# A change to a kernel

A Trainium2 kernel in raw Bass. Each change is traced through the code before it is run; then its result is given, and at the end why.

## The inputs

From the reference program:

~~~python
D_MODEL = 1024
BATCH = 1
SEQ = 512
DEPTH = 2
HEAD_DIM = 64
HEADS_A = 8
VDIM_A = 2 * HEAD_DIM
WIDTH_A = HEADS_A * VDIM_A
DILATED_GROUPS = ((128, 1), (512, 4), (2048, 16))
N_GROUPS_B = 3
HEADS_PER_GROUP_B = 4
HEADS_B = N_GROUPS_B * HEADS_PER_GROUP_B
WIDTH_B = HEADS_PER_GROUP_B * HEAD_DIM
D_FF = 4 * D_MODEL
ROPE_THETA = 500000.0
ROT_FRACTION = 4
Q_BLOCK = 128
EPS = 1e-6
NEG_INF = -1e30
Q_A_COLS = HEADS_A * 2 * HEAD_DIM
K_A_COLS = HEADS_A * 2 * HEAD_DIM
V_A_COLS = HEADS_A * VDIM_A
QKV_B_COLS = HEADS_B * HEAD_DIM
GATE_COLS = 2 * D_MODEL
IN_COLS = Q_A_COLS + K_A_COLS + V_A_COLS + 3 * QKV_B_COLS + GATE_COLS
IN_SPLITS = (
    Q_A_COLS,
    Q_A_COLS + K_A_COLS,
    Q_A_COLS + K_A_COLS + V_A_COLS,
    Q_A_COLS + K_A_COLS + V_A_COLS + QKV_B_COLS,
    Q_A_COLS + K_A_COLS + V_A_COLS + 2 * QKV_B_COLS,
    Q_A_COLS + K_A_COLS + V_A_COLS + 3 * QKV_B_COLS,
)
DEPTH_2 = 1
GRID_W = 64
CTX_LEN = 256
N_MOD = 6
MLA_HEADS = 4
MLA_NOPE = 128
def setup_inputs(seed=0):
    out = dict(first_inputs(seed))
    for name, value in second_inputs(seed + 1).items():
        if name != "x":
            out[name + "_2"] = value
    return out
def setup_inputs(seed=0):
    import zlib
    import numpy as np
    out = dict(_drawn_inputs(seed))
    spreads = {}
    factors = {'norm_mix_g': 8.0,
     'norm_mlp_g': 2.691,
     'qk_gain_a': 8.0,
     'lambda_a': 8.0,
     'subln_g_a': 8.0,
     'qk_gain_b': 8.0,
     'gate_bias': 8.0,
     'ctx_2': 6.885,
     'c_ctx_2': 3.566,
     'b_ada_2': 8.0,
     'g_norm1_2': 32.764,
     'g_cq_2': 47.748,
     'w_uq_2': 4.277,
     'g_ckv_2': 56.733,
     'g_qn_2': 42.21,
     'g_kn_2': 45.189,
     'conv_qk_2': 21.878,
     'b_igate_2': 64.0,
     'b_fgate_2': 4.682,
     'g_mlstm_2': 64.0,
     'g_norm2_2': 64.0}
    for name, (base, spread) in spreads.items():
        noise = np.random.default_rng([zlib.crc32(name.encode()), seed]).standard_normal(out[name].shape)
        drawn = base * np.exp(spread * noise) if base else spread * noise
        out[name] = __import__('jax').numpy.asarray(drawn.astype(out[name].dtype))
    for name, factor in factors.items():
        out[name] = (out[name] * factor).astype(out[name].dtype)
    return out
~~~

## The kernel

This version passes the check below. Parts that the changes do not touch are left out, as marked.

~~~python
from contextlib import ExitStack, contextmanager
import numpy as np
import concourse.bass as bass
from concourse import mybir
F32 = mybir.dt.float32
F32R = mybir.dt.float32r
I32 = mybir.dt.int32
U32 = mybir.dt.uint32
BF16 = mybir.dt.bfloat16
ACT = mybir.ActivationFunctionType
ALU = mybir.AluOpType
X = mybir.AxisListType.X
P = 128
D = 1024
KB = D // P
T = 512
TB = T // P
CTX = 256
TA = CTX + T
# ... lines 20 to 22 left out
FF = 4096
FB = FF // P
# ... lines 25 to 27 left out
BANK = 512
# ... lines 29 to 43 left out
PEER_HEADS = 8
# ... lines 45 to 66 left out
        sems = [ctx.enter_context(nc.semaphore(n)) for n in names]
# ... lines 68 to 72 left out
def bank(ps, i, n=BANK):
    return ps[:, i * BANK:i * BANK + n]
def refine(step, dve, y, sums, scale, work):
    step(dve.tensor_tensor(work, y, y, ALU.mult))
    step(dve.scalar_tensor_tensor(work, sums, EPS / scale, work, ALU.add, ALU.mult))
    step(dve.tensor_scalar(work, work, -0.5 * scale, 1.5, ALU.mult, ALU.add))
    step(dve.tensor_tensor(y, y, work, ALU.mult))
# ... lines 80 to 83 left out
A_FIRST, B_FIRST = 24, 88
A_STEPS, B_STEPS = HEADS_A * TB, 4 * TB
RAWS, SLOTS_W = 3, 5
GATE_UNIT, WB_UNIT, WA_UNIT, OUT_UNIT = 48, 64, 72, 80
GATE_TILE, WB_TILE, WA_TILE, OUT_TILE, TILES = 48, 64, 66, 74, 82
# ... lines 89 to 117 left out
    def at(name, offset, *shape, dt=F32):
        return nc.alloc_sbuf_tensor_at(name, [P, *shape], dt, offset=base + offset)
    K = 1024
    V = Named()
    V.raw = at("mix_raw", 32 * K, RAWS, D)
    V.w = at("mix_w", 44 * K, 2, SLOTS_W, D, dt=F32R)
    V.oa = at("mix_oa", 84 * K, KB, T)
    V.y = [at("mix_y_high", 84 * K, KB, T, dt=F32R), at("mix_y_low", 156 * K, KB, T, dt=F32R)]
    V.aq, V.ak, V.av, V.bq, V.bk, V.bv = ([at(f"mix_{n}{i}", (100 + 24 * i + o) * K, *shape) for i in range(2)]
                                          for n, o, shape in (("aq", 0, (4, T)), ("ak", 8, (4, T)), ("av", 16, (TB, T)),
                                                              ("bq", 0, (3, T)), ("bk", 6, (3, T)),
                                                              ("bv", 12, (TB, 3 * P))))
    V.mask = at("mix_mask", 118 * K, TB, W_B, dt=BF16)
    gates = [at("mix_gate0", 100 * K, 9, T), at("mix_gate1", 142 * K, 3, T), at("mix_gate2", 124 * K, 4, T)]
    V.gate = [gates[0][:, m] for m in range(9)] + [gates[1][:, m] for m in range(3)] + [gates[2][:, m] for m in range(4)]
    V.ob = at("mix_ob", 148 * K, 2, 2, T, dt=F32R)
    V.pa, V.wa, V.waT = at("mix_pa", 156 * K, 2, 2, T), at("mix_wa", 164 * K, 2, T), at("mix_waT", 168 * K, 2, T)
    V.sb, V.pb, V.pbT = at("mix_sb", 156 * K, 2, W_B), at("mix_pb", 162 * K, 2, W_B), at("mix_pbT", 168 * K, 2, W_B)
    V.sq = at("mix_sq", 174 * K, T)
    V.qn = at("mix_qn", 176 * K, 2, T)
    V.o = at("mix_o", 180 * K, 2, TB, P)
# ... lines 139 to 142 left out
    V.small = {}
    for name, n in names:
        V.small[name] = at(f"mix_{name}", spot, n)
        spot += (4 * n + 31) // 32 * 32
    return V
def mix_stage(nc, M, V, d, layer):
    s = V.small
    names = ([f"raw_here{n}" for n in range(RAWS)] +
# ... lines 151 to 166 stand in the diff
        def width(i):
            return 3 * P * 2 if 24 <= i < GATE_TILE else D
# ... lines 169 to 180 left out
        def _(sp):
            for i in range(TILES):
# ... lines 183 to 193 left out
                sp.dma_start(V.raw[:, i % RAWS, 0:width(i)], src).then_inc(raw_here[i % RAWS], 16)
        @block.gpsimd
        def _(pool):
            for i in LATE:
                n = width(i)
# ... lines 199 to 204 stand in the diff
            qk_back = {}
            def group(u, k):
                kind, _, _, b = unit_kind(u)
                if k == 0 and u >= 2:
                    pe.wait_ge(freed[u % 2], u // 2)
# ... lines 210 to 381 left out
            for m in range(KB):
                u = OUT_UNIT + m
                pe.wait_ge(freed[u % 2], u // 2)
                i = OUT_TILE + m
                pe.wait_ge(*lo_count(i))
                for k in range(KB):
                    if m == 0:
                        pe.wait_ge(y_ready, k + 1)
                    for n, (x, y) in enumerate(PASSES):
# ... lines 391 to 400 stand in the diff
                was = i - SLOTS_W
                if was >= 0:
                    if was >= GATE_TILE:
                        act.wait_ge(unit_done, was + 1 if was < WB_TILE else (WB_UNIT + 4 * (was - WB_TILE) + 4
                                                                              if was < WA_TILE else was + 7))
# ... lines 406 to 409 left out
                act.copy(V.w[:, HI, i % SLOTS_W, 0:n], V.raw[:, i % RAWS, 0:n]).then_inc(hi_done, 1)
            def unit_first(u):
                kind, part, which, b = unit_kind(u)
                act.wait_ge(unit_done, u + 1)
                if kind == "G":
# ... lines 415 to 418 left out
                    act.activation(V.gate[which], proj(u), ACT.Identity,
                                   bias=M.gate_bias[:, (which + 8) % 16:(which + 8) % 16 + 1]).then_inc(freed[u % 2], 1)
# ... lines 421 to 442 left out
            def unit_back(u):
# ... lines 444 to 451 left out
                act.activation(dst[:, :, b * P:(b + 1) * P],
                               M.ps[:, SIX:SIX + n * P].rearrange("p (c t) -> p c t", c=n), ACT.Identity,
                               scale=gain).then_inc(turned_back, 1)
# ... lines 455 to 508 left out
            for j in range(HALVES + 1):
# ... lines 510 to 512 left out
                if not odd:
# ... lines 514 to 516 left out
                    if j >= A_FIRST + 12 and (j - A_FIRST - 12) % 8 == 0 and (j - A_FIRST - 12) // 8 < HEADS_A:
                        h = (j - A_FIRST - 12) // 8
                        act.wait_ge(o_turned, h + 1)
                        act.activation(V.oa[:, h], bank(M.ps, 6), ACT.Identity,
                                       scale=M.subln[:, 0:1]).then_inc(turned_back, 1)
# ... lines 522 to 559 left out
            for k in range(KB):
                act.copy(M.H[:, HI, k], V.oa[:, k]).then_inc(oa_high, 1)
            high(WB_TILE + SLOTS_W)
            for m in range(KB, 2 * KB):
                act.wait_ge(freed[m % 2], (GATE_UNIT + m) // 2 + 1)
                step(act.activation(V.gate[m], V.gate[m], ACT.Sigmoid))
                act.sem_inc(opened, 1)
            high(WB_TILE + 1 + SLOTS_W)
            for m in range(KB):
                high(WA_TILE + SLOTS_W + m)
                act.wait_ge(mixed, m + 1)
# ... lines 571 to 576 stand in the diff
            def low(i):
                if i in LATE:
                    return
                n = width(i)
                dve.wait_ge(hi_done, i + 1)
# ... lines 582 to 723 left out
            for m in range(KB):
# ... lines 725 to 730 left out
                if m >= 2:
                    dve.wait_ge(y_ready, m - 1)
                elif m == 0:
                    dve.wait_ge(qk_turned, qk_count(GATE_UNIT))
                dve.tensor_tensor(V.qn[:, m % 2], V.gate[KB + m], V.gate[m], ALU.add).then_inc(mixed, 1)
                dve.wait_ge(y_high, m + 1)
                dve.tensor_tensor(V.y[LO][:, m], V.qn[:, m % 2], V.y[HI][:, m], ALU.subtract).then_inc(y_ready, 1)
            for m in range(KB):
                u = OUT_UNIT + m
                dve.wait_ge(unit_done, u + 1)
                dve.scalar_tensor_tensor(M.x[:, m], proj(u), M.mod[:, 2 * KB + m, 0:1], M.x[:, m], ALU.mult,
# ... lines 742 to 751 stand in the diff
            block, squares, summed, root, scaled, high, ready, act_done, dve_done, sq_used):
        @block.scalar
# ... lines 754 to 765 stand in the diff
                act.activation(M.H[:, HI, k], tmp[:, k % 2], ACT.Identity, bias=shift_col[:, k:k + 1],
# ... lines 767 to 782 stand in the diff
                dve.tensor_tensor(tmp[:, k % 2], M.x[:, k], rstd[:, :], ALU.mult).then_inc(scaled, 1)
                dve.wait_ge(scaled, k + 1)
                step(dve.tensor_scalar(raw[:, k % 2], tmp[:, k % 2], M.gs[:, k:k + 1], shift_col[:, k:k + 1],
# ... lines 786 to 802 stand in the diff
                sp.dma_start(E.raw_u[:, j], u_tiles[first * G + g * G + j]).then_inc(u_here[j], 16)
            def next_u(g, j):
                sp.wait_ge(u_ready, g * G + (j + 1))
                load_u(g + 1, j)
# ... lines 807 to 812 stand in the diff
                next_u(g, 2)
# ... lines 814 to 817 left out
                sp.dma_start(E.raw_v, v_tiles[first + g + 1]).then_inc(v_here, 16)
            next_u(GROUPS - 2, 2)
            next_u(GROUPS - 2, 3)
            sp.wait_ge(v_ready, (GROUPS - 1) * G)
            sp.dma_start(E.raw_v, v_tiles[first + (GROUPS - 1)]).then_inc(v_here, 16)
        def side_tile(j):
            return side.tiles[:, j]
# ... lines 825 to 839 stand in the diff
            dve.wait_ge(side.rows_here, 16 * len(side.rows))
            dve.wait_ge(side.here[j], g * (KB // slots * 16) + 16 * (m // slots + 1))
            tile = side_tile(j)
            for c, cond in enumerate(side.conds):
                to = tile
                if c + 1 < len(side.conds):
                    to = side.product[:, :]
                step(dve.tensor_tensor_reduce(to, tile, cond, 1.0, 0.0, ALU.mult, ALU.add,
                                              accum_out=side.sums[:, c, m:m + 1]))
            dve.sem_inc(side_used, 1)
# ... lines 850 to 861 left out
        def downs(pe, g):
            pe.wait_ge(v_ready, g * G + G)
            pe.wait_ge(coef_ready, g * G + 2 * G)
            for m in range(KB):
# ... lines 866 to 870 left out
                last.then_inc(v_done, 1)
        @block.tensor
        def _(pe):
            pe.sem_inc(u_done, G)
            pe.sem_inc(v_done, KB)
            ups(pe, 0)
            with pe.Fori(0, GROUPS - 1) as g:
# ... lines 878 to 883 stand in the diff
            act.sem_inc(activated, G)
            def high_u(g, j):
                act.wait_ge(u_here[j], g * 16 + 16)
                act.wait_ge(u_done, g * G + (G - SLOTS + j + 1))
                step(act.copy(E.u[:, HI, j % SLOTS], E.raw_u[:, j]))
                act.sem_inc(u_high, 1)
            def high_down(g):
                act.wait_ge(v_done, g * KB + KB)
                for j in range(G):
                    act.wait_ge(scaled, g * G + (j + 1))
# ... lines 894 to 913 left out
            with act.Fori(0, GROUPS - 2) as g:
                high_down(g)
                activations(g + 1, True)
                step.again()
# ... lines 918 to 923 stand in the diff
            dve.sem_inc(added, 4)
            dve.sem_inc(coef_ready, G)
# ... lines 926 to 929 left out
            def low_down(g):
                for j in range(G):
                    dve.wait_ge(coef_high, g * G + (j + 1))
# ... lines 933 to 969 left out
def setup_stage(nc, M, d, base):
    def at(name, offset, *shape, dt=F32):
        return nc.alloc_sbuf_tensor_at(name, [P, *shape], dt, offset=base + 1024 * offset)
    SLOTS = 8
    SUMS = 48
    ring, rows, opened = at("set_ring", 0, SLOTS, D), at("set_rows", 32, 3, D), at("set_open", 44, 3, D)
# ... lines 976 to 1047 left out
    def col(name):
        at, n = COLS[name]
        return M.cols[:, at:at + n]
# ... lines 1051 to 1088 left out
def split_places(nc, ctx, name, slots):
    def split(part, *shape):
        return ctx.enter_context(nc.sbuf_tensor(f"{name}_{part}", [P, 2, *shape], F32R))
    E = Named()
    E.slots = slots
    E.h, E.u, E.v, E.coef = split("h", KB, T), split("u", slots, D), split("v", 4, D), split("coef", 4, T)
    return E
def mlp_places(nc, base):
    def at(name, offset, *shape, dt=F32):
        return nc.alloc_sbuf_tensor_at(name, [P, *shape], dt, offset=base + 1024 * offset)
    E = Named()
    E.slots = 2
    E.u, E.v, E.coef = (at("mlp_u", 32, 2, E.slots, D, dt=F32R), at("mlp_v", 48, 2, 4, D, dt=F32R),
                        at("mlp_coef", 80, 2, 4, T, dt=F32R))
    E.raw_u, E.raw_v, E.act = at("mlp_raw_u", 96, 4, D), at("mlp_raw_v", 112, 4, D), at("mlp_act", 128, 4, T)
# ... lines 1104 to 1109 stand in the diff
    lam.lam = M.lam
    def col(name):
        at, n = COLS[name]
        return M.cols[:, at:at + n]
    def mod(i):
        return M.mod[:, i * KB:(i + 1) * KB, 0]
# ... lines 1116 to 1127 stand in the diff
        else:
            side.w, side.first, side.rows = d["w_ada2"], 0, [M.cond_rows[1], M.cond_rows[2]]
        side.slots = 4
# ... lines 1131 to 1137 stand in the diff
    N = Named()
    N.H = at("h", 0, 2, KB, TA, dt=F32R)
    N.raw, N.w = at("raw", 48, 3, D), at("w", 60, 2, 3, D, dt=F32R)
    N.cq, N.ckv, N.krg = at("cq", 84, 2, T), at("ckv", 88, TA), at("krg", 91, TA)
    N.vx = at("vx", 94, AB, ML_HEADS, P + 1)
    N.og = at("og", 106.5, TB, T)
    N.w_krg, N.raw_krg = at("w_krg", 106.5, 2, KB, 80, dt=F32R), at("raw_krg", 111.5, KB, 80)
# ... lines 1145 to 1155 stand in the diff
    N.bias, N.cells = at("bias", 179, 2, 4, AB, AB), at("cells", 180.25, 2, 64)
    N.tot = at("tot", 180.875, AB)
    N.grow, N.starts = at("grow", 181, T), at("starts", 183, TA)
    N.cols, N.g_qn, N.gcol = at("cols", 186, NCOLS2), at("g_qn", 186.34375, 2), at("gcol", 186.375, 2)
    N.gs_c = at("gs_c", 186.40625, KB)
    N.qn, N.qr, N.kn, N.kr = at("qn", 0, 4, T), at("qr", 8, 4, T), at("kn", 16, 4, TA), at("kr", 28, 4, TA)
    N.vm = at("vm", 40, AB, MLA_HEADS, P)
    N.zero = at("zero", 124.5, P)
    N.a, N.am, N.e = at("a", 52, T), at("am", 54, T), at("e", 56, 2, T)
    N.part = at("part", 60, TB, P)
    N.sqn, N.sqr, N.sqkn, N.sqkr = at("sqn", 62, T), at("sqr", 64, T), at("sqkn", 66, TA), at("sqkr", 69, TA)
    N.hq, N.hk, N.wq, N.wk = at("hq", 72, T), at("hk", 74, TA), at("wq", 77, T), at("wk", 79, TA)
    N.mix = at("mix", 62, 2, KB, T, dt=F32R)
    N.w_mla = at("w_mla", 114.5, 2560)
    N.p, N.pT = at("p", 114.5, 2, TA), at("pT", 120.5, TA)
    N.mask, N.wt = at("mask", 135, 2, T), at("wt", 139, 2, T)
    N.hs = at("hs", 149, 2, TB, P)
    N.cos, N.sin, N.rot = at("cos", 158, TA), at("sin", 161, TA), at("rot", 164, P)
    N.out_raw = at("out_raw", 165, 3, D)
    N.em, N.den = at("em", 177, 2, TB, 4), at("den", 177.25, TB)
    N.ss, N.rs, N.rwork = at("ss", 177.5, TB), at("rs", 177.75, TB), at("rwork", 178, TB)
    N.peak, N.z, N.rz = at("peak", 178.25, 2), at("z", 178.5, 2), at("rz", 178.75, 1)
    N.out_w = [(at("out_hi0", 143, D, dt=F32R), at("out_lo0", 182, D, dt=F32R)),
               (at("out_hi1", 0, D, dt=F32R), at("out_lo1", 4, D, dt=F32R)),
               (at("out_hi2", 8, D, dt=F32R), at("out_lo2", 12, D, dt=F32R))]
    return N
COLUMN_TILES = 15
def columns_stage(nc, M, N, d):
# ... lines 1184 to 1186 left out
        at, n = COLS2[name]
        return N.cols[:, at:at + n]
    def mod(i, c):
        return M.mod[:, i * KB:(i + 1) * KB, c]
# ... lines 1191 to 1194 left out
    def two(first, rows=P):
        return M.ps[0:rows, first * BANK:(first + 2) * BANK].rearrange("p (h n) -> p h n", h=2)[:, :, 0:HALF]
# ... lines 1197 to 1208 stand in the diff
        raw_here = (raw_here0, raw_here1, raw_here2)
        def lo_count(j):
            if j == 3:
                return lo_dve, 1
# ... lines 1213 to 1226 stand in the diff
            for dst, src in ((N.gsel[0], d["gsel"][0]), (N.gsel[1], d["gsel"][1]), (N.gcol, d["gcol"]),
                             (N.starts, d["starts"])):
                sp.dma_start(dst[:, :], src).then_inc(second_here, 16)
            sp.dma_start(N.sel[:, :, :], d["sel"]).then_inc(sel_here, 16)
            for j in range(3, COLUMN_TILES):
                sp.wait_ge(*lo_count(j - 3))
                sp.dma_start(N.raw[:, j % 3], d["w_in2"][j]).then_inc(raw_here[j % 3], 16)
                if j == 7:
                    sp.wait_ge(h_ready, KB)
# ... lines 1236 to 1261 left out
        def _(pe):
# ... lines 1263 to 1266 left out
            def turned(tile, k, spans, stop_inc):
# ... lines 1268 to 1270 left out
                if stop_inc:
# ... lines 1272 to 1284 stand in the diff
                    if k == 0:
                        pe.wait_ge(*lo_count(j))
                    turned(j, k, [(CTX, T, j * BANK)] if j < 2 else both(2), k == KB - 1)
                if k == 0:
                    pe.wait_ge(lo_pool, 4)
# ... lines 1290 to 1379 left out
        def _(act):
            step = Steps(act, act_done)
            act.preload_act_table_set(LN_EXP)
            def high_tile(j):
                if j >= 3:
# ... lines 1385 to 1403 stand in the diff
                act.wait_ge(scaled, k + 1)
                step(act.activation(N.H[:, HI, k, 0:CTX], N.tmp[:, k % 2, 0:CTX], ACT.Identity, bias=mod(0, 1)[:, k:k + 1],
                                    scale=N.gs_c[:, k:k + 1]))
                step(act.activation(natural(N.H[:, HI, k, CTX:TA]), lat(N.tmp[:, k % 2, CTX:TA]), ACT.Identity,
                                    bias=mod(0, 0)[:, k:k + 1], scale=M.gs[:, k:k + 1]))
                act.sem_inc(high, 1)
# ... lines 1410 to 1460 left out
            for b in range(AB):
                act.wait_ge(v_done, b + 1)
# ... lines 1463 to 1465 left out
            high_tile(14)
            for b in range(TB):
                act.wait_ge(o_done, b + 1)
                act.activation(N.og[:, b], bank(M.ps, O_BANKS[b]), ACT.Sigmoid).then_inc(o_open, 1)
# ... lines 1470 to 1476 stand in the diff
            step(dve.scalar_tensor_tensor(N.gs_c[:, :], mod(1, 1), 1.0, cols("g1"), ALU.add, ALU.mult))
            step(dve.tensor_scalar(N.g_qn[:, :], cols("g_qn"), float((P + 64) ** -0.5), None, ALU.mult))
            dve.wait_ge(root, 1)
            refine(step, dve, N.rstd[:, :], sums, 1.0 / D, N.work[:, :])
            for k in range(KB):
                if k >= 2:
                    dve.wait_ge(high, k - 1)
# ... lines 1484 to 1561 left out
            total = N.cells[:, :, 24:48].rearrange("p w (h b) -> p w h b", h=4)
# ... lines 1563 to 1580 left out
def attend_stage(nc, M, N, d):
    def cols(name):
        at, n = COLS2[name]
# ... lines 1584 to 1586 left out
    def two(first, rows=P):
# ... lines 1588 to 1604 left out
    slots["o", 3] = len(slots)
    def slot_bank(*key):
# ... lines 1607 to 1623 stand in the diff
            for m in range(KB):
                if m >= RING:
                    sp.wait_ge(w_low, m - RING + 1)
                sp.dma_start(N.out_raw[:, m % RING], d["w_out2"][m]).then_inc(raw_here[m % RING], 16)
        @block.gpsimd
        def _(pool):
            pool.memset(N.zero[:, :], 0.0).then_inc(zeroed, 1)
            for m in range(KB):
# ... lines 1632 to 1637 stand in the diff
                r = slots[key]
                if r >= 2:
# ... lines 1640 to 1787 left out
            pe.wait_ge(w_low, 2)
# ... lines 1789 to 1793 left out
            for m in range(2, KB):
                pe.wait_ge(w_low, m + 1)
# ... lines 1796 to 1801 stand in the diff
            act.preload_act_table_set(LN_EXP)
            def decays(c, b):
# ... lines 1804 to 1809 left out
                for a in range(lo // P, hi // P):
                    src = N.am if b == a + 2 else N.a
                    last = act.activation(N.e[:, i % 2, a * P:(a + 1) * P], src[:, a * P:(a + 1) * P], ACT.Exp,
                                          bias=N.bias[:, way, h, a + 2, b:b + 1])
# ... lines 1814 to 1834 left out
            act.activation(N.em[:, :, :, :], N.cells[:, :, 48:64].rearrange("p w (a h) -> p w a h", h=4), ACT.Exp,
                           scale=-1.0).then_inc(em_ready, 1)
# ... lines 1837 to 1863 left out
            def weigh(n):
# ... lines 1865 to 1867 left out
                act.activation(halves(N.p[:, n % 2]), two(0), ACT.Exp, bias=N.peak[:, n % 2:n % 2 + 1],
                               accum_out=N.z[:, n % 2:n % 2 + 1]).then_inc(exped, 1)
            def high_out(m):
                act.wait_ge(raw_here[m % RING], 16 * (m // RING + 1))
# ... lines 1872 to 1877 stand in the diff
                late(n, 0)
# ... lines 1879 to 1883 left out
                act.copy(N.pT[:, :], M.ps[:, 2 * BANK:2 * BANK + TA]).then_inc(turned_back, 1)
# ... lines 1885 to 1892 left out
            high_out(2)
# ... lines 1894 to 1899 stand in the diff
            g_qn, g_kn = N.g_qn, cols("g_kn")
# ... lines 1901 to 1920 left out
            def close_combo(c):
# ... lines 1922 to 1926 left out
                sums = nd[:, :, :, P]
# ... lines 1928 to 1931 left out
                to = N.hs[:, h % 2] if way == 0 else N.part[:, :, :]
# ... lines 1933 to 2027 left out
    def at(name, offset, *shape, dt=F32):
        return nc.alloc_sbuf_tensor_at(f"peer_{name}", [P, *shape], dt, offset=base + int(offset * 1024))
# ... lines 2030 to 2034 left out
    Q.sv, Q.si, Q.at = at("sv", 78, TB, H2, TOPK), at("si", 82, TB, H2, TOPK), at("at", 86, TB, H2, TOPK, dt=U32)
# ... lines 2036 to 2040 left out
    Q.first, Q.z = at("first", 110, TB, H), at("z", 110.25, TB, H)
# ... lines 2042 to 2051 left out
    Q.rows = at("rows", 158, 4, D)
# ... lines 2053 to 2057 left out
    H2, RING = 2 * PEER_HEADS, 3
# ... lines 2059 to 2230 left out
    G, HALF_T = 8, P // 2
# ... lines 2232 to 2287 left out
def experts_stage(nc, M, Q, d, spread_dram, rows_here, out):
    G = 4
    with stage(nc, *[f"u_here{n}" for n in range(4)], *[f"v_here{n}" for n in range(4)], "w_here_even", "w_here_odd",
               "u_high", "u_ready", "v_high", "v_ready", "u_done", "v_done", "activated", "scaled", "coef_high",
               "coef_ready", "rows_used", "own_open", "own_ready", "taken", "turned", "added", "written", "act_done",
               "dve_done") as (block, *sems):
# ... lines 2294 to 2302 left out
                sp.dma_start(Q.raw_u[:, t % 4], d["u_tiles"][t]).then_inc(u_here[t % 4], 16)
# ... lines 2304 to 2306 left out
                sp.dma_start(Q.raw_v[:, t % 4], d["v_tiles"][t // 4][:, t % 4]).then_inc(v_here[t % 4], 16)
# ... lines 2308 to 2419 left out
        def _(dve):
# ... lines 2421 to 2429 left out
            def scale(t):
# ... lines 2431 to 2476 left out
            for m in range(KB):
                dve.wait_ge(turned, m + 1)
                dve.scalar_tensor_tensor(M.x[:, m], bank(M.ps, 6 + m % 2), M.mod[:, 5 * KB + m, 0:1], M.x[:, m], ALU.mult,
                                         ALU.add).then_inc(added, 1)
def block_two(nc, M, d, base, out):
    def mod(i, c=0):
# ... lines 2483 to 2493 stand in the diff
    experts_stage(nc, M, Q, d, spread_dram, M.rows_here, out)
def build(nc, d, out):
    with ExitStack() as ctx:
        def sb(name, *shape, dt=F32):
            return ctx.enter_context(nc.sbuf_tensor(name, [P, *shape], dt))
        M = Named()
        M.ps = ctx.enter_context(nc.psum_tensor("ps", [P, 8 * BANK], F32))
        M.side_here = [[ctx.enter_context(nc.semaphore(f"side_here{layer}_{j}")) for j in range(5)]
                       for layer in range(2)]
        M.rows_here = [ctx.enter_context(nc.semaphore(f"rows_here{j}")) for j in range(4)]
        M.x = sb("x", KB, T)
        M.ident, M.ones, M.eps = sb("ident", P), sb("ones", P), sb("eps", 1)
        M.gs, M.g2, M.lam = sb("gs", KB), sb("g2", KB), sb("lam", 2)
        M.cols = sb("cols", NCOLS)
        M.mods = [sb("mod_first", 48, 1), sb("mod_second", 48, 1), sb("mod_third", 48, 2)]
        M.gcol, M.subln, M.nlam, M.gate_bias = sb("gcol", 4), sb("subln_s", 1), sb("nlam", 1), sb("gate_bias_s", 16)
        M.cos16, M.sin16 = sb("cos16", TB, 16), sb("sin16", TB, 16)
        M.CC, M.SS = sb("rope_cos", 4, TB, 16), sb("rope_sin", 4, TB, 16)
        d["mask"] = nc.dram_tensor("mask16", (P, TB, W_B), BF16, kind="Internal").ap()
        M.cond_rows = nc.dram_tensor("cond_rows", (3, P, D), F32, kind="Internal").ap()
        with ExitStack() as first:
            H = first.enter_context(nc.sbuf_tensor("mix_h", [P, 2, KB, T], F32R))
            M.H = H
            base = nc.sbuf_base - 32 * 1024
# ... lines 2518 to 2520 left out
def tiles(w):
# ... lines 2522 to 2578 left out
    L["w_up"] = np.concatenate([tiles(w) for w in a["w_mlp_up"]])
# ... lines 2580 to 2621 left out
    L["u_tiles"] = a["expert_u"][0].reshape(P, NKEYS, KB, P).transpose(1, 3, 2, 0).reshape(NKEYS, P, D)
    L["v_tiles"] = a["expert_v"][0].reshape(P, 32, 4, D).transpose(1, 0, 2, 3)
# ... lines 2624 to 2626 left out
    for base, p in ((0, pos // 64), (32, pos % 64)):
# ... lines 2628 to 2633 left out
    for base in (0, 32):
# ... lines 2635 to 2664 left out
~~~

## The check

Each version is built for the chip and then run in the instruction-level simulator with its race detector on. The run must end, and the outputs must be finite and agree with the reference within bounds. A version can fail by a data race, a semaphore race, a deadlock, NaN or inf, wrong values, a read of memory that it has not written, or a refusal by the build. The simulator fills memory that was never written with NaN and refuses most reads of bytes that still belong to an earlier tile.

## Change 1, to the kernel above

~~~diff
--- before.py
+++ after.py
@@ -151,16 +151,18 @@
              ["hi_done", "lo_dve", "lo_pool", "tile_used", "unit_done", "freed_even", "freed_odd", "squared", "summed",
               "rooted", "roped", "qk_turned", "turned", "o_turned", "ob_turned", "turned_back", "scored", "peaked", "exped",
               "weighed", "valued", "o_taken", "o_squared", "o_ms", "o_rooted", "o_normed", "z_ready", "b_taken", "ob_high",
-              "ob_low", "mask_here", "opened", "oa_high", "oa_low", "mixed", "y_high", "y_ready", "act_done",
-              "dve_done"])
+              "ob_low", "mask_here", "opened", "oa_high", "oa_low", "mixed", "y_high", "y_ready", "sq_made", "sq_added",
+              "act_done", "dve_done"])
     with stage(nc, *names) as (block, *sems):
         raw_here = sems[:RAWS]
         (hi_done, lo_dve, lo_pool, tile_used, unit_done, freed_even, freed_odd, squared, summed,
          rooted, roped, qk_turned, turned, o_turned, ob_turned, turned_back, scored, peaked, exped,
          weighed, valued, o_taken, o_squared, o_ms, o_rooted, o_normed, z_ready, b_taken, ob_high,
-         ob_low, mask_here, opened, oa_high, oa_low, mixed, y_high, y_ready, act_done,
-         dve_done) = sems[RAWS:]
+         ob_low, mask_here, opened, oa_high, oa_low, mixed, y_high, y_ready, sq_made, sq_added,
+         act_done, dve_done) = sems[RAWS:]
         freed = (freed_even, freed_odd)
+        squares = (V.qn[:, 0], V.qn[:, 1], V.sq[:, :])
+        total = V.o[:, 0].rearrange("p b d -> p (b d)")
         def lo_count(i):
             late = sum(1 for t in LATE if t <= i)
             return (lo_pool, late) if i in LATE else (lo_dve, i + 1 - late)
@@ -199,6 +201,7 @@
                 pool.wait_ge(hi_done, i + 1)
                 pool.tensor_tensor(V.w[:, LO, i % SLOTS_W, 0:n], V.raw[:, i % RAWS, 0:n], V.w[:, HI, i % SLOTS_W, 0:n],
                                    ALU.subtract).then_inc(lo_pool, 1)
+            add_squares(pool, squares, total, sq_made, sq_added)
         @block.tensor
         def _(pe):
             back = 0
@@ -391,10 +394,17 @@
                         last = pe.matmul(proj(u), V.w[:, x, i % SLOTS_W, k * P:(k + 1) * P], V.y[y][:, k],
                                          start=k + n == 0, stop=k == KB - 1 and n == 2)
                 last.then_inc(unit_done, 1)
+            sum_squares(pe, M, bank(M.ps, 6), squares, total, sq_made, sq_added)
         @block.scalar
         def _(act):
             step = Steps(act, act_done)
             act.preload_act_table_set(LN_EXP)
+            def square(m):
+                u = OUT_UNIT + m
+                act.wait_ge(freed[u % 2], u // 2 + 1)
+                if m >= 3:
+                    act.wait_ge(sq_added, m - 3 if m > 3 else 1)
+                act.activation(squares[m % 3], M.x[:, m], ACT.Square).then_inc(sq_made, 1)
             def high(i):
                 n = width(i)
                 act.wait_ge(raw_here[i % RAWS], 16 * (i // RAWS + 1))
@@ -571,6 +581,9 @@
                 act.copy(V.y[HI][:, m], V.qn[:, m % 2]).then_inc(y_high, 1)
             for i in range(WA_TILE + SLOTS_W + KB, TILES):
                 high(i)
+                square(i - WA_TILE - SLOTS_W - KB)
+            for m in range(TILES - WA_TILE - SLOTS_W - KB, KB):
+                square(m)
         @block.vector
         def _(dve):
             step = Steps(dve, dve_done)
@@ -742,10 +755,22 @@
                                          ALU.add).then_inc(freed[u % 2], 1)
                 if WA_TILE + SLOTS_W + KB + m < TILES:
                     low(WA_TILE + SLOTS_W + KB + m)
-def split_norm_stage(nc, M, base, g_col, scale_col, shift_col):
+def add_squares(pool, squares, total, sq_made, sq_added):
+    for m in range(1, KB - 1):
+        pool.wait_ge(sq_made, m + 1)
+        if m > 1:
+            pool.wait_ge(sq_added, m - 1)
+        pool.tensor_tensor(total, squares[0] if m == 1 else total, squares[m % 3], ALU.add).then_inc(sq_added, 1)
+def sum_squares(pe, M, out, squares, total, sq_made, sq_added):
+    pe.wait_ge(sq_added, KB - 2)
+    pe.matmul(out, M.ones[:, :], total, start=True, stop=False)
+    pe.wait_ge(sq_made, KB)
+    pe.matmul(out, M.ones[:, :], squares[(KB - 1) % 3], start=False, stop=True)
+def split_norm_stage(nc, M, base, g_col, scale_col, shift_col, sums_bank=None):
     def at(name, offset, *shape):
         return nc.alloc_sbuf_tensor_at(f"{name}_{len(M.norms)}", [P, *shape], F32, offset=base + 1024 * offset)
     M.norms.append(None)
+    sums = bank(M.ps, sums_bank or 0)
     sq, ln, rstd, work, tmp, raw = (at("norm_sq", 156, 2, T), at("norm_ln", 160, T), at("norm_rstd", 162, T),
                                     at("norm_work", 164, T), at("norm_tmp", 166, 2, T), at("norm_raw", 170, 2, T))
     with stage(nc, "squares", "summed", "root", "scaled", "high", "ready", "act_done", "dve_done", "sq_used") as (
@@ -754,12 +779,13 @@
         def _(act):
             step = Steps(act, act_done)
             act.preload_act_table_set(LN_EXP)
-            for k in range(KB):
-                if k >= 2:
-                    act.wait_ge(sq_used, k - 1)
-                act.activation(sq[:, k % 2], M.x[:, k], ACT.Square).then_inc(squares, 1)
-            act.wait_ge(sq_used, KB)
-            step(act.activation(ln[:, :], bank(M.ps, 0), ACT.Ln, bias=M.eps[:, 0:1], scale=1.0 / D))
+            if sums_bank is None:
+                for k in range(KB):
+                    if k >= 2:
+                        act.wait_ge(sq_used, k - 1)
+                    act.activation(sq[:, k % 2], M.x[:, k], ACT.Square).then_inc(squares, 1)
+                act.wait_ge(sq_used, KB)
+            step(act.activation(ln[:, :], sums, ACT.Ln, bias=M.eps[:, 0:1], scale=1.0 / D))
             act.activation(rstd[:, :], ln[:, :], ACT.Exp, scale=-0.5).then_inc(root, 1)
             for k in range(KB):
                 act.wait_ge(scaled, k + 1)
@@ -767,16 +793,16 @@
                                scale=M.gs[:, k:k + 1]).then_inc(high, 1)
         @block.tensor
         def _(pe):
-            for k in range(KB):
-                pe.wait_ge(squares, k + 1)
-                pe.matmul(bank(M.ps, 0), M.ones[:, :], sq[:, k % 2], start=k == 0,
-                          stop=k == KB - 1).then_inc(sq_used, 1)
+            if sums_bank is None:
+                for k in range(KB):
+                    pe.wait_ge(squares, k + 1)
+                    pe.matmul(sums, M.ones[:, :], sq[:, k % 2], start=k == 0, stop=k == KB - 1).then_inc(sq_used, 1)
         @block.vector
         def _(dve):
             step = Steps(dve, dve_done)
             step(dve.scalar_tensor_tensor(M.gs[:, :], scale_col, 1.0, g_col, ALU.add, ALU.mult))
             dve.wait_ge(root, 1)
-            refine(step, dve, rstd[:, :], bank(M.ps, 0), 1.0 / D, work[:, :])
+            refine(step, dve, rstd[:, :], sums, 1.0 / D, work[:, :])
             for k in range(KB):
                 if k >= 2:
                     dve.wait_ge(ready, k - 1)
@@ -786,17 +812,17 @@
                                        ALU.mult, ALU.add))
                 dve.wait_ge(high, k + 1)
                 dve.tensor_tensor(M.H[:, LO, k], raw[:, k % 2], M.H[:, HI, k], ALU.subtract).then_inc(ready, 1)
-def gated_mlp_stage(nc, M, E, u_tiles, v_tiles, first, groups, side):
+def gated_mlp_stage(nc, M, E, u_tiles, v_tiles, first, groups, side, ctx=None):
     G = 4
     GROUPS = groups
     SLOTS = E.slots
     with stage(nc, *[f"u_here{j}" for j in range(G)],
                "v_here", "u_high", "u_ready", "v_high", "v_ready", "u_done", "activated",
                "scaled", "coef_high", "coef_ready", "v_done", "added", "act_done", "dve_done",
-               "side_used") as (block, *s):
+               "side_used", "sq_made", "sq_added", "ctx_here", "ctx_made", "ctx_added") as (block, *s):
         u_here = s[:G]
         (v_here, u_high, u_ready, v_high, v_ready, u_done, activated, scaled,
-         coef_high, coef_ready, v_done, added, act_done, dve_done, side_used) = s[G:]
+         coef_high, coef_ready, v_done, added, act_done, dve_done, side_used, sq_made, sq_added, ctx_here, ctx_made, ctx_added) = s[G:]
         @block.sync
         def _(sp):
             def load_u(g, j):
@@ -807,6 +833,8 @@
             for j in range(G):
                 load_u(0, j)
             sp.dma_start(E.raw_v, v_tiles[first]).then_inc(v_here, 16)
+            if ctx is not None:
+                sp.dma_start(E.ctx[:, :, :], ctx).then_inc(ctx_here, 16)
             next_u(0, 0)
             next_u(0, 1)
             with sp.Fori(0, GROUPS - 2) as g:
@@ -825,15 +853,30 @@
         def side_source(i):
             return side.w[i]
         slots = side.slots
+        squares = [E.act[:, j] for j in range(3)]
+        total = E.act[:, 3]
         @block.gpsimd
         def _(pool):
             for c, row in enumerate(side.rows):
                 pool.dma_start(side.conds[c], row).then_inc(side.rows_here, 16)
+            if ctx is not None:
+                pool.wait_ge(ctx_here, 16)
+                for k in range(KB):
+                    if k:
+                        pool.wait_ge(ctx_added, k)
+                    to = E.ctx_sq if k else E.ctx_sum
+                    pool.tensor_tensor(to[:, :], E.ctx[:, k], E.ctx[:, k], ALU.mult).then_inc(ctx_made, 1)
+                    pool.wait_ge(ctx_made, k + 1)
+                    if k:
+                        pool.tensor_tensor(E.ctx_sum[:, :], E.ctx_sum[:, :], E.ctx_sq[:, :], ALU.add).then_inc(ctx_added, 1)
+                    else:
+                        pool.sem_inc(ctx_added, 1)
             pool.sem_inc(side_used, slots)
             with pool.Fori(0, 48 // slots) as g:
                 for j in range(slots):
                     pool.wait_ge(side_used, g * slots + (j + 1))
                     pool.dma_start(side_tile(j), side_source(side.first + g * slots + j)).then_inc(side.here[j], 16)
+            add_squares(pool, squares, total, sq_made, sq_added)
         def side_sums(dve, step, g, m):
             slots = side.slots
             j = m % slots
@@ -878,6 +921,10 @@
                 ups(pe, g + 1)
                 downs(pe, g)
             downs(pe, GROUPS - 1)
+            if ctx is not None:
+                pe.wait_ge(ctx_added, KB)
+                pe.matmul(M.ps[:, CTX:2 * CTX], M.ones[:, :], E.ctx_sum[:, :], start=True, stop=True)
+            sum_squares(pe, M, bank(M.ps, 1), squares, total, sq_made, sq_added)
         @block.scalar
         def _(act):
             step = Steps(act, act_done)
@@ -918,6 +965,13 @@
             high_down(GROUPS - 2)
             activations(GROUPS - 1, False)
             high_down(GROUPS - 1)
+            for m in range(KB):
+                act.wait_ge(added, 4 + (GROUPS - 1) * KB + m + 1)
+                if m == 0:
+                    act.wait_ge(coef_ready, GROUPS * G + G)
+                if m >= 3:
+                    act.wait_ge(sq_added, m - 3 if m > 3 else 1)
+                act.activation(squares[m % 3], M.x[:, m], ACT.Square).then_inc(sq_made, 1)
         @block.vector
         def _(dve):
             step = Steps(dve, dve_done)
@@ -1104,6 +1158,7 @@
     E.tiles, E.product, E.rows = at("mlp_tiles", 136, 4, D), at("mlp_product", 152, D), at("mlp_rows", 174, 2, D)
     E.raw_u, E.raw_v, E.act, E.tiles = E.raw_u[:, :, :], E.raw_v[:, :, :], E.act[:, :, :], E.tiles[:, :, :]
     E.sums = at("mlp_sums", 182, 2, KB)
+    E.ctx, E.ctx_sq, E.ctx_sum = at("mlp_ctx", 160, KB, CTX), at("mlp_ctx_sq", 168, CTX), at("mlp_ctx_sum", 169, CTX)
     return E
 def block_one(nc, M, d, base):
     lam = Named()
@@ -1116,12 +1171,13 @@
     M.norms = []
     V, E = mix_places(nc, base), mlp_places(nc, base)
     E.h = M.H
+    M.ctx = E.ctx
     for layer in range(DEPTH):
         M.mod = M.mods[layer]
         params_stage(nc, M, lam, d["cols"], None, layer)
-        split_norm_stage(nc, M, base, col("g_mix"), mod(1), mod(0))
+        split_norm_stage(nc, M, base, col("g_mix"), mod(1), mod(0), 1 if layer else None)
         mix_stage(nc, M, V, d, layer)
-        split_norm_stage(nc, M, base, col("g_mlp"), mod(4), mod(3))
+        split_norm_stage(nc, M, base, col("g_mlp"), mod(4), mod(3), 6)
         side = Named()
         if layer == 0:
             side.w, side.first, side.rows = d["w_ada"], 48, [M.cond_rows[0]]
@@ -1131,7 +1187,8 @@
         side.conds = [E.rows[:, c] for c in range(len(side.rows))]
         side.tiles, side.product, side.sums, side.out = E.tiles, E.product, E.sums, M.mods[layer + 1]
         side.here, side.rows_here = M.side_here[layer][0:4], M.side_here[layer][4]
-        gated_mlp_stage(nc, M, E, d["w_up"], d["w_down"], layer * (FB // 4), FB // 4, side)
+        gated_mlp_stage(nc, M, E, d["w_up"], d["w_down"], layer * (FB // 4), FB // 4, side,
+                        d["ctx"] if layer else None)
 def two_places(nc, base):
     def at(name, offset, *shape, dt=F32):
         return nc.alloc_sbuf_tensor_at(f"two_{name}", [P, *shape], dt, offset=base + int(offset * 1024))
@@ -1145,11 +1202,11 @@
     N.mq_raw, N.mk_raw = at("mq_raw", 114.5, 2, T + 2), at("mk_raw", 118.75, 2, TA + 4)
     N.gsel = [at("gsel_i", 118.5625, 36), at("gsel_f", 124.8125, 36)]
     N.mq, N.mk = at("mq", 125, 2, T), at("mk", 129, 2, TA)
-    N.ctx, N.rows = at("ctx", 135, KB, CTX), at("rows", 135, 4, TA)
+    N.rows = at("rows", 135, 4, TA)
     N.nat_a, N.nat_d, N.nat_m = at("nat_a", 147, T), at("nat_d", 149, TA), at("nat_m", 152, T)
     N.sel = at("sel", 154, 8, P)
-    N.sq, N.rstd, N.work = at("sq", 158, 2, TA), at("rstd", 164, TA), at("work", 167, TA)
-    N.tmp, N.plain = at("tmp", 170, 2, TA), at("plain", 176, 2, TA)
+    N.rstd, N.work = at("rstd", 168, TA), at("work", 171, TA)
+    N.tmp, N.plain = at("tmp", 174, 2, TA), at("plain", 135, 2, TA)
     N.sqc, N.sqk = at("sqc", 158, 2, T), at("sqk", 162, TA)
     N.rq, N.rk, N.lwork = at("rq", 165, T), at("rk", 167, TA), at("lwork", 170, TA)
     N.conv, N.sig = at("conv", 173, 2, T), at("sig", 177, T)
@@ -1197,12 +1254,12 @@
     def halves(x):
         return x.rearrange("p (h n) -> p h n", h=2)
     with stage(nc, "raw_here0", "raw_here1", "raw_here2", "krg_here", "first_here", "second_here", "sel_here",
-               "grow_here", "late_here", "squares", "sq_used", "root", "scaled", "high", "h_ready", "hi_done", "lo_pool",
+               "grow_here", "late_here", "root", "scaled", "high", "h_ready", "hi_done", "lo_pool",
                "lo_dve", "tile_used", "unit_done", "copied", "gated", "rows_in", "biased", "logs", "squared", "summed",
                "rooted", "refined", "latent_done", "nat_ready", "spread", "bordered", "convolved", "opened", "conv_done",
                "v_done", "v_copied", "o_done", "o_open", "act_done", "dve_done") as (
             block, raw_here0, raw_here1, raw_here2, krg_here, first_here, second_here, sel_here,
-            grow_here, late_here, squares, sq_used, root, scaled, high, h_ready, hi_done, lo_pool,
+            grow_here, late_here, root, scaled, high, h_ready, hi_done, lo_pool,
             lo_dve, tile_used, unit_done, copied, gated, rows_in, biased, logs, squared, summed,
             rooted, refined, latent_done, nat_ready, spread, bordered, convolved, opened, conv_done,
             v_done, v_copied, o_done, o_open, act_done, dve_done):
@@ -1213,14 +1270,13 @@
             return lo_pool, j + 1
         def hi_count(j):
             return j + 1 if j < 3 else j + 2
-        sums = M.ps[:, 6 * BANK + CTX:8 * BANK]
+        sums = M.ps[:, CTX:2 * BANK]
         jobs = [(N.mq_raw[:, n], n, T, 0, N.mq[:, n], 0, 0.125) for n in range(2)]
         jobs += [(N.mk_raw[:, n], 2 + n, CTX, 0, N.mk[:, n], 0, 1.0) for n in range(2)]
         jobs += [(N.mk_raw[:, n], 2 + n, T, CTX + 2, N.mk[:, n], CTX, 1.0) for n in range(2)]
         @block.sync
         def _(sp):
             sp.dma_start(N.cols[:, :], d["cols2"]).then_inc(first_here, 16)
-            sp.dma_start(N.ctx[:, :, :], d["ctx"]).then_inc(first_here, 16)
             for j in range(3):
                 sp.dma_start(N.raw[:, j], d["w_in2"][j]).then_inc(raw_here[j], 16)
             sp.dma_start(N.raw_krg[:, :, :], d["w_krg"]).then_inc(krg_here, 16)
@@ -1272,13 +1328,6 @@
                     last.then_inc(unit_done, 1)
             def both(first):
                 return [(0, HALF, first * BANK), (HALF, HALF, (first + 1) * BANK)]
-            pe.wait_ge(squares, 1)
-            for k in range(KB):
-                pe.wait_ge(squares, k + 1)
-                pe.matmul(M.ps[:, 6 * BANK + CTX:7 * BANK], M.ones[:, :], N.sq[:, k % 2, 0:CTX],
-                          start=k == 0, stop=k == KB - 1)
-                pe.matmul(bank(M.ps, 7), M.ones[:, :], N.sq[:, k % 2, CTX:TA], start=k == 0,
-                          stop=k == KB - 1).then_inc(sq_used, 1)
             for k in range(KB):
                 pe.wait_ge(h_ready, k + 1)
                 for j in range(3):
@@ -1385,19 +1434,11 @@
                     act.wait_ge(*used(j - 3))
                 act.wait_ge(raw_here[j % 3], 16 * (j // 3 + 1))
                 act.copy(N.w[:, HI, j % 3], N.raw[:, j % 3]).then_inc(hi_done, 1)
-            act.wait_ge(first_here, 32)
-            for k in range(KB):
-                if k >= 2:
-                    act.wait_ge(sq_used, k - 1)
-                step(act.activation(N.sq[:, k % 2, 0:CTX], N.ctx[:, k], ACT.Square))
-                step(act.activation(N.sq[:, k % 2, CTX:TA], M.x[:, k], ACT.Square))
-                act.sem_inc(squares, 1)
-            for j in range(3):
-                high_tile(j)
-            act.wait_ge(sq_used, KB)
             step(act.activation(N.rstd[:, :], sums, ACT.Ln, bias=M.eps[:, 0:1], scale=1.0 / D))
             step(act.activation(N.rstd[:, :], N.rstd[:, :], ACT.Exp, scale=-0.5))
             act.sem_inc(root, 1)
+            for j in range(3):
+                high_tile(j)
             act.wait_ge(krg_here, 16)
             act.copy(N.w_krg[:, HI], N.raw_krg[:, :, :]).then_inc(hi_done, 1)
             for k in range(KB):
@@ -1470,7 +1511,7 @@
         @block.vector
         def _(dve):
             step = Steps(dve, dve_done)
-            dve.wait_ge(first_here, 32)
+            dve.wait_ge(first_here, 16)
             for c in range(2):
                 step(dve.tensor_tensor(M.mod[:, :, c], M.mod[:, :, c], cols("ada_b"), ALU.add))
             step(dve.scalar_tensor_tensor(M.gs[:, :], mod(1, 0), 1.0, cols("g1"), ALU.add, ALU.mult))
@@ -1607,17 +1648,18 @@
         return (4 + slots[key] % 2) * BANK
     nd = M.ps[:, 6 * BANK:8 * BANK].rearrange("p (g n) -> p g n", g=2)[:, :, 0:2 * P + 2].rearrange(
         "p g (a d) -> p g a d", a=2)
-    U_N, RING = 3, 3
+    RING = 3
+    squares, total = (N.e[:, 0], N.e[:, 1], N.am[:, :]), N.a[:, :]
     with stage(nc, "raw_here0", "raw_here1", "raw_here2", "v_done", "v_copied", "q_done", "k_done", "q_sq", "k_sq",
                "q_sum", "k_sum", "q_root", "k_root", "q_normed", "k_normed", "q_rot", "k_rot", "q_roped", "k_roped",
                "filled", "taken", "masked", "decayed", "weighed", "summed", "em_ready", "h_taken", "ss_ready", "s_root",
                "hn_ready", "o_high", "scored", "peaked", "exped", "scaled", "turned", "turned_back", "valued", "m_high",
-               "m_low", "w_high", "w_low", "tile_done", "added", "zeroed", "act_done", "dve_done") as (
+               "m_low", "w_high", "w_low", "tile_done", "added", "zeroed", "sq_made", "sq_added", "act_done", "dve_done") as (
             block, raw_here0, raw_here1, raw_here2, v_done, v_copied, q_done, k_done, q_sq, k_sq,
             q_sum, k_sum, q_root, k_root, q_normed, k_normed, q_rot, k_rot, q_roped, k_roped,
             filled, taken, masked, decayed, weighed, summed, em_ready, h_taken, ss_ready, s_root,
             hn_ready, o_high, scored, peaked, exped, scaled, turned, turned_back, valued, m_high,
-            m_low, w_high, w_low, tile_done, added, zeroed, act_done, dve_done):
+            m_low, w_high, w_low, tile_done, added, zeroed, sq_made, sq_added, act_done, dve_done):
         raw_here = (raw_here0, raw_here1, raw_here2)
         @block.sync
         def _(sp):
@@ -1632,6 +1674,7 @@
                 pool.wait_ge(w_high, m + 1)
                 hi, lo = N.out_w[m % RING]
                 pool.tensor_tensor(lo[:, :], N.out_raw[:, m % RING], hi[:, :], ALU.subtract).then_inc(w_low, 1)
+            add_squares(pool, squares, total, sq_made, sq_added)
         @block.tensor
         def _(pe):
             def fill(key):
@@ -1796,6 +1839,7 @@
                 if m >= 4:
                     pe.wait_ge(added, m - 3)
                 project(m, range(KB))
+            sum_squares(pe, M, bank(M.ps, 6), squares, total, sq_made, sq_added)
         @block.scalar
         def _(act):
             step = Steps(act, act_done)
@@ -1872,6 +1916,11 @@
                 if m >= RING:
                     act.wait_ge(tile_done, m - RING + 1)
                 act.copy(N.out_w[m % RING][0][:, :], N.out_raw[:, m % RING]).then_inc(w_high, 1)
+            def square(m):
+                act.wait_ge(added, m + 1)
+                if m >= 3:
+                    act.wait_ge(sq_added, m - 3 if m > 3 else 1)
+                act.activation(squares[m % 3], M.x[:, m], ACT.Square).then_inc(sq_made, 1)
             weigh(0)
             for n in range(HEAD_STEPS):
                 h, b = divmod(n, TB)
@@ -1894,6 +1943,9 @@
             out_high(3)
             for m in range(3, KB):
                 high_out(m)
+                square(m - 3)
+            for m in range(KB - 3, KB):
+                square(m)
         @block.vector
         def _(dve):
             step = Steps(dve, dve_done)
@@ -2483,11 +2535,12 @@
         return M.mod[:, i * KB:(i + 1) * KB, c]
     M.mod = M.mods[2]
     N = two_places(nc, base)
+    N.ctx = M.ctx
     columns_stage(nc, M, N, d)
     attend_stage(nc, M, N, d)
     Q = peer_places(nc, base)
     M.H = Q.h
-    split_norm_stage(nc, M, base, M.g2[:, :], mod(4), mod(3))
+    split_norm_stage(nc, M, base, M.g2[:, :], mod(4), mod(3), 6)
     spread_dram = nc.dram_tensor("expert_weights", (NKEYS, P, DENSE), F32, kind="Internal").ap()
     route_stage(nc, M, Q, d)
     spread_stage(nc, M, Q, spread_dram)
~~~

### Trace

1. Hunks in order.
 - Mix names: adds `sq_made` and `sq_added`, `squares` = `V.qn[:,0]`, `V.qn[:,1]`, `V.sq`, and `total` = `V.o[:,0]`.
 - Mix pool, PE and ACT: `add_squares` after the `LATE` loop, `sum_squares` into bank 6, and `square(m)` around the last `high` calls.
 - Helpers: `add_squares`, `sum_squares`. `split_norm_stage` gains `sums_bank` and skips its own squares when it is given.
 - MLP: new `ctx` DMA, Pool chain on `ctx_here`/`ctx_made`/`ctx_added`, squares in `E.act`, sums in bank 0 (columns 256..511) and bank 1.
 - `mlp_places`: `E.ctx` at 160K, `ctx_sq` 168K, `ctx_sum` 169K. `block_one` passes banks 1 and 6.
 - `two_places`: `rstd` 168K, `work` 171K, `tmp` 174K, `plain` 135K; `N.sq` goes.
 - Columns: `squares` and `sq_used` go, `sums` becomes columns 256..1023, the `first_here` wait drops to 16.
 - Attend: squares in `N.e` and `N.am`, `total` in `N.a`, Pool and PE helpers at the end, ACT squares interleaved with `high_out`. `block_two` passes bank 6.

2. `add_squares` counts, KB = 8. m = 1 waits `sq_made` 2, adds slots 0 and 1, and `sq_added` becomes 1. m = 2 waits 3 and `sq_added` 1, giving 2. m = 6 waits 7 and 5, giving 6. PE waits `KB - 2` = 6, then reads slot 7 % 3 = 1 after `sq_made` 8. All eight squares are counted once.

3. Are slots reused too early? Square 3 writes slot 0, read by the add giving 1; its wait is 1. Square 4 writes slot 1, same add, wait 1. Square 5 writes slot 2, read by the add giving 2, wait 2. Square 7 writes slot 1, read by the add giving 4, wait 4. `m - 3 if m > 3 else 1` closes this.

4. Mix ordering on ACT. The loop runs i = 79, 80, 81 (66 + 5 + 8 = 79, `TILES` 82), so it calls `square(0)`, `square(1)`, `square(2)`. None has m >= 3, so none waits on `sq_added`. Squares 3..7 follow `high(81)`. Pool needs `hi_done` up to 82 at most before `add_squares`, and ACT supplies those first. `square(0)` waits `freed_even` 41; unit 80 entered with 40 and DVE makes it 41. No cycle.

5. Mix memory. Does `V.qn` still have a reader at square 0? The `freed` increment of unit 80 follows `unit_done` 81, whose matmuls waited `y_ready` 8, so both DVE reads of each slot and the ACT copies (through `y_high`) are done. `V.sq` (174K..176K) lies past `y_low` (156K..172K). Bank 6 was last printed as read for `V.oa`, ahead of all the output units.

6. Norm with `sums_bank` 6: ACT reads with Ln, then Exp increments `root`, and DVE reads the bank only after `root`. ACT and VectorE may not touch one PSUM bank and quadrant together, as the Trainium skill's PSUM page states; `dve.wait_ge(root, 1)` keeps them apart.

7. MLP. `added` starts at 4 and ends the last group at 4 + GROUPS*8; the wait `4 + (GROUPS - 1) * KB + m + 1` picks block m of it. `coef_ready` ends at G + GROUPS*G, which the m = 0 wait requires before `E.act` is overwritten. Pool finishes its `side_used` loop first; no printed `side_used` producer depends on `sq_added`. The last squares follow all of ACT's `high_down` work, so no cycle shows.

8. Context chain on Pool: k = 0 makes `ctx_made` 1, waits it, raises `ctx_added` to 1. k = 1 waits 1, makes 2, waits 2, adds to 2. k = 7 ends at 8, which PE waits for. Bytes 160K..170K miss `mlp_product` (152K..156K) and `mlp_rows` (174K..182K). Down banks are in left-out lines, so bank 0 against a down reader stays open.

9. Columns. `tmp` is 2*768*4 = 6 KiB, 174K..180K; `plain` is 135K..141K; `ctx` 160K..168K ends where `rstd` begins. PE overwrites banks 0 and 1 first after `pe.wait_ge(h_ready, k + 1)`, downstream of `root`, refine, `scaled` and `high`. The removed ACT wait on `first_here` covered `N.ctx`, which is no longer read there; `gs_c` reaches ACT through `scaled`. One DMA gives `first_here` 16, matching the DVE wait.

10. Attend, ACT order. The printed tail is:
 `for m in range(3, KB): high_out(m); square(m - 3)`.
 - m = 3: `high_out(3)` makes `w_high` 4; `square(0)` waits `added` 1.
 - m = 4: `w_high` 5; `square(1)`.
 - m = 5: `w_high` 6; `square(2)`, still no `sq_added` wait.
 - m = 6: `high_out(6)` makes `w_high` 7; `square(3)` waits `added` 4, then `act.wait_ge(sq_added, 1)`.
 - m = 7: `high_out(7)` would make `w_high` 8.

11. Who raises `sq_added` to 1? Only Pool, in `add_squares`, at its m = 1 add. That call stands after `for m in range(KB):`, whose body has `pool.wait_ge(w_high, m + 1)`. The last trip, m = 7, waits `w_high` 8. Pool's waits are taken in program order, so the first add cannot be reached earlier.

12. Could `w_high` reach 8 otherwise? Its printed increment is the `act.copy(...).then_inc(w_high, 1)` in `high_out(m)`, which also matches Pool's count of one per tile. The eighth is `high_out(7)`, behind `square(3)` on the same ACT stream. ACT holds at `sq_added` >= 1 with `w_high` 7; Pool holds at `w_high` >= 8 with `sq_added` 0. PE then waits `w_low` 8 and the stage never ends.

13. Is the cycle dependent on timing? No: `added` 4 is reachable (tile 3 needs `w_low` 4), so ACT always arrives at the blocked wait. The mix stage escapes because its in-loop squares stop at 2; here the loop reaches 3 and 4.

14. Weighing. The ring counts, the moved buffers and the norm reads hold in the printed lines. The unseen items include the down banks and whether the parameter stage uses bank 1, neither shown to fail. The ACT–Pool cycle in the attend stage is certain on every schedule, so the forecast is a deadlock there.

Verdict before the run: it deadlocks (chance of passing: 3 in 100).

### Result

The version deadlocked.

~~~text
DeadlockException: Deadlock detected!
simulate(): machine quiescent with 9 timeline(s) still parked — deadlock:
  Core 0: ACT waits for PL, PL waits for ACT.
  The program has branches, so an instruction said to be still to come may never run.
  Core 0: ACT is stuck at I-19787 (Activation, kernel.py:1923): sq_added (Sem126) is 0 and must be >= 1. PL I-18298 (TensorTensor, kernel.py:763) would add 1, but comes 1 instruction after I-18296, where PL is stuck; 5 more instructions would add to it.
  Core 0: PL is stuck at I-18296 (TensorTensor, kernel.py:1676): w_high (Sem120) is 7 and must be >= 8. ACT I-19790 (TensorCopy, kernel.py:1918) would add 1, but comes 2 instructions after I-19787, where ACT is stuck.
  Core 0: SP is stuck at I-20856 (EventSemaphore, just before kernel.py:71): barrier_Pool_Activation_PE_DVE_SP_release (Sem97) is 0 and must be >= 1. PL I-20858 (EventSemaphore, just after kernel.py:763) would add 4, but comes 14 instructions after I-18296, where PL is stuck; 9 more instructions would add to it.
  Core 0: PE is stuck at I-19258 (EventSemaphore, just before kernel.py:1825): w_low (Sem121) is 7 and must be >= 8. PL I-18296 (TensorTensor, kernel.py:1676) would add 1, but PL is stuck at it.
  Core 0: DVE is stuck at I-20837 (TensorScalarPtr, kernel.py:2075): tile_done (Sem122) is 7 and mu
~~~

## Trying a fix

Steps 10 to 13 found this fault. ACT at line 1923 needs `sq_added` (Sem126) 1, Pool at line 1676 needs `w_high` (Sem120) 8, now 7. A repair must keep squares 3 and 4 behind `high_out(7)`; moving them keeps Pool's order and the overlap of squares 0 to 2.

~~~diff
--- before.py
+++ after.py
@@ -1944,6 +1944,7 @@
             for m in range(3, KB):
                 high_out(m)
-                square(m - 3)
-            for m in range(KB - 3, KB):
+                if m < 6:
+                    square(m - 3)
+            for m in range(3, KB):
                 square(m)
         @block.vector
~~~

The loop now makes squares 0 to 2, whose only wait is on `added`; squares 3 to 7 follow `high_out(7)`, so `w_high` reaches 8 before any wait on `sq_added`. `sq_made` still ends at 8 and the slot waits are unchanged. No place moves. The remaining risk is a fault in later stages, or a left-out reader of the reused bytes or bank 6, that the deadlock hid. A pass is likely. Chance of passing: 88 in 100.

The patched version passed the check.

The run confirms that the attend stage ends; the patched version was not run on a chip. The patch cures the fault and gives up only the place of `square(3)` ahead of `high_out(7)`. "must keep squares 3 and 4 behind `high_out(7)`" is false: `square(4)` already stood behind it, and Pool's first add could instead move into its tile loop. The other hunks were not tested alone.

## Why change 1 failed

Each engine meets its waits in program order, as the code and the message show, so a wait on one engine may not stand ahead of an increment that its partner needs before it can meet that wait. Here the wait of `square(3)` on `sq_added` stood ahead of `high_out(7)`, and Pool needs the `w_high` increment of `high_out(7)` before its first add. Before the change the attend stage made no squares of `M.x`: ACT's last loop held only `high_out(m)`, with no wait on work that Pool does after its tile loop, and the norm stage made the squares itself. A chip would hang too: the Trainium skill's page on debugging hangs lists unsatisfiable semaphore waits as a cause. Not run there.

The trace in hindsight. The verdict before the run was right. Steps 10 to 12 decided it, and they hold; step 12 also foresaw PE held at `w_low` 8. Step 5 on bank 6 and step 8 on the down banks rested on left-out lines, and step 5 did not test `total` in `V.o[:, 0]`. The deadlock does not settle these, but the patched version leaves those lines unchanged and met no fault in the simulator, which proves nothing about the chip.

To carry over. When work for one engine is interleaved into a loop and its partner's work is appended after the partner's loop, find the first trip whose new wait needs the appended part, and check whether the partner's loop can finish without anything that stands after that wait, in that trip or a later one.
